# A change to a kernel

A Trainium2 kernel in Tile for eight cores. Each change is traced through the code before it is run; then its result is given, and at the end why.

## The inputs

From the reference program:

~~~python
D_MODEL = 2048
BATCH = 1
SEQ = 256
DEPTH = 2
HEAD_DIM = 128
N_HEADS = D_MODEL // HEAD_DIM
MIX_WIDTH = N_HEADS * HEAD_DIM
N_SB_HEADS = N_HEADS // 2
N_FOX_HEADS = N_HEADS - N_SB_HEADS
SB_WIDTH = N_SB_HEADS * HEAD_DIM
FOX_WIDTH = N_FOX_HEADS * HEAD_DIM
P_IN = 3 * SB_WIDTH + 4 * FOX_WIDTH + N_FOX_HEADS
D_FF = (11 * D_MODEL) // 4
N_EXPERTS = 8
TOP_K = 2
D_FF_EXPERT = D_MODEL // 2
BLOCK_Q = 128
N_QUERY_CHUNKS = 8
NORM_EPS = 1e-6
kernel_name = "hybrid_stickbreak_fox_moe_trunk"
_drawn_inputs = setup_float32
def setup_float32(seed: int = 0) -> dict:
    key = jax.random.key(0)
    ks = jax.random.split(key, 20)
    n_dense = (DEPTH + 1) // 2
    n_moe = DEPTH // 2
    nrm = jax.random.normal
    f32 = jnp.float32
    def gain(k, shape):
        return 1.0 + 0.02 * nrm(k, shape, f32)
    return {
        "x": nrm(ks[0], (BATCH, SEQ, D_MODEL), f32),
        "attn_norm": gain(ks[1], (DEPTH, D_MODEL)),
        "w_in": nrm(ks[2], (DEPTH, D_MODEL, P_IN), f32) * D_MODEL ** -0.5,
        "b_forget": 0.1 * nrm(ks[3], (DEPTH, N_FOX_HEADS), f32),
        "fox_q_norm": gain(ks[4], (DEPTH, HEAD_DIM)),
        "fox_k_norm": gain(ks[5], (DEPTH, HEAD_DIM)),
        "sb_out_norm": gain(ks[6], (DEPTH, SB_WIDTH)),
        "fox_out_norm": gain(ks[7], (DEPTH, FOX_WIDTH)),
        "w_out": nrm(ks[8], (DEPTH, MIX_WIDTH, D_MODEL), f32) * MIX_WIDTH ** -0.5,
        "ffn_norm": gain(ks[9], (DEPTH, D_MODEL)),
        "dense_w_gate": nrm(ks[10], (n_dense, D_MODEL, D_FF), f32) * D_MODEL ** -0.5,
        "dense_w_up": nrm(ks[11], (n_dense, D_MODEL, D_FF), f32) * D_MODEL ** -0.5,
        "dense_w_down": nrm(ks[12], (n_dense, D_FF, D_MODEL), f32) * D_FF ** -0.5,
        "router_w": nrm(ks[13], (n_moe, D_MODEL, N_EXPERTS), f32) * D_MODEL ** -0.5,
        "moe_w_gate": nrm(ks[14], (n_moe, N_EXPERTS, D_MODEL, D_FF_EXPERT), f32) * D_MODEL ** -0.5,
        "moe_w_up": nrm(ks[15], (n_moe, N_EXPERTS, D_MODEL, D_FF_EXPERT), f32) * D_MODEL ** -0.5,
        "moe_w_down": nrm(ks[16], (n_moe, N_EXPERTS, D_FF_EXPERT, D_MODEL), f32) * D_FF_EXPERT ** -0.5,
        "final_norm": gain(ks[17], (D_MODEL,)),
    }
def setup_float32(seed=0):
    import zlib
    import numpy as np
    out = dict(_drawn_inputs(seed))
    spreads = {}
    factors = {'fox_q_norm': 7.249, 'fox_k_norm': 4.584, 'fox_out_norm': 2.913, 'final_norm': 2.826}
    for name, (base, spread) in spreads.items():
        noise = np.random.default_rng([zlib.crc32(name.encode()), seed]).standard_normal(out[name].shape)
        drawn = base * np.exp(spread * noise) if base else spread * noise
        out[name] = __import__('jax').numpy.asarray(drawn.astype(out[name].dtype))
    for name, factor in factors.items():
        out[name] = (out[name] * factor).astype(out[name].dtype)
    return out
def setup_inputs():
    return {k: jnp.asarray(v).astype(jnp.bfloat16) for k, v in setup_float32(0).items()}
~~~

## The kernel

This version passes the check below. Parts that the changes do not touch are left out, as marked.

~~~python
import concourse.tile as tile
import concourse.bass as bass
from concourse import mybir
BF = mybir.dt.bfloat16
HF = mybir.dt.float16
F32 = mybir.dt.float32
ALU = mybir.AluOpType
ACT = mybir.ActivationFunctionType
AX = mybir.AxisListType
A8 = ("core_a", "core_b", "hbm")
GROUPS = [list(range(8))]
P = 128
EPS = 1e-6
SCALE = 128 ** -0.5
NEG = -30000.0
NX = 10
WARM = 6
ET = mybir.EngineType
MANUAL = {ET.PE}
CAP = 56
def input_shard_spec():
    return {
# ... lines 23 to 34 left out
        "moe_w_up": (None, A8, None, None),
        "moe_w_down": (None, A8, None, None),
    }
def kernel(tc, ins, outs):
# ... lines 39 to 46 left out
    with ExitStack() as st:
# ... lines 48 to 51 left out
        xn = cp.tile([P, 2, 256], BF, name="xn")
        gr0 = cp.tile([4, P], BF, name="gr0")
        gr = cp.tile([14, P], BF, name="gr")
        wf = cp.tile([P, 3, 2, 8], BF, name="wf")
        bfr = cp.tile([1, 2], BF, name="bfr")
        with nc.allow_non_contiguous_dma(reason="small"):
            nc.sync.dma_start(out=xn[:], in_=ins["x"][0, :, bass.ds(pid * 256, 256)].rearrange("(b p) c -> p b c", p=P))
            nc.scalar.dma_start(out=gr0[:], in_=ins["attn_norm"].rearrange("l (j p) -> (l j) p", p=P))
            nc.sync.dma_start(out=wf[:, 0], in_=ins["w_in"][0, bass.ds(pid * 256, 256), 7168:7176].rearrange("(j p) e -> p j e", p=P))
        nc.scalar.preload_act_table_set("natural_log_exp_and_others")
        def late_loads():
            with nc.allow_non_contiguous_dma(reason="small"):
                nc.scalar.dma_start(out=gr[0:4, :], in_=ins["ffn_norm"].rearrange("l (j p) -> (l j) p", p=P))
                nc.scalar.dma_start(out=gr[4:6, :], in_=ins["final_norm"].rearrange("(j p) -> j p", p=P))
                nc.scalar.dma_start(out=gr[6:8, :], in_=ins["sb_out_norm"][:, :])
                nc.scalar.dma_start(out=gr[8:10, :], in_=ins["fox_out_norm"][:, :])
                nc.scalar.dma_start(out=gr[10:12, :], in_=ins["fox_q_norm"][:, :])
                nc.scalar.dma_start(out=gr[12:14, :], in_=ins["fox_k_norm"][:, :])
                nc.scalar.dma_start(out=wf[:, 2], in_=ins["router_w"][0].rearrange("(j p) e -> p j e", p=P))
                nc.scalar.dma_start(out=bfr[:], in_=ins["b_forget"].rearrange("l o -> o l"))
        hist = []
        clock = [4.0]
        w_at = {}
        def wdma(key, cost, o, i, depth=3):
            d = nc.sync.dma_start(out=o, in_=i)
            clock[0] += cost
            w_at.setdefault(key, []).append(clock[0])
            if len(hist) >= depth:
                tc.add_manual_dep(d.ins, hist[-depth].ins.name, mybir.DependencyInfo(mybir.DependencyClass.Sync, mybir.DependencyReason.DATA), reason="throttle")
            hist.append(d)
        win = {}
        wout = {}
        def load_attn(l, tag):
            w = wp.tile([P, 16, 896], BF, name=f"win{l}", tag=tag)
            win[l] = w
            src = ins["w_in"][l].rearrange("(t p) c -> p t c", p=P)
            if l == 0:
                for k in range(16):
                    if k == 10:
                        with nc.allow_non_contiguous_dma(reason="small"):
                            nc.sync.dma_start(out=wf[:, 1], in_=ins["w_in"][1, bass.ds(pid * 256, 256), 7168:7176].rearrange("(j p) e -> p j e", p=P))
                    wdma("in0", 0.75, w[:, k:k + 1, :], src[:, k:k + 1, bass.ds(pid * 896, 896)], 5 if k > 5 else 4)
            else:
                for i, base in enumerate((3072, 4096, 0, 1024, 6144, 2048, 5120)):
                    for h in range(2):
                        wdma((l, i) if h == 0 else "in1", 1.5, w[:, 8 * h:8 * h + 8, i * P:(i + 1) * P], src[:, 8 * h:8 * h + 8, bass.ds(pid * P + base, P)])
            wo = wp.tile([P, 8, 2, 256], BF, name=f"wout{l}", tag=f"wout{l}")
            wout[l] = wo
            for j in range(2):
                for h in range(2):
                    wdma((l, h) if j + h < 2 else f"out{l}", 0.9, wo[:, 4 * h:4 * h + 4, j, :], ins["w_out"][l, j * 1024 + h * 512:j * 1024 + (h + 1) * 512, :].rearrange("(r p) c -> p r c", p=P))
        def split(key, o, i, n):
            step = 16 // n
            for k in range(n):
                wdma(key, 2.88e6 / n / 290e3, o[:, k * step:(k + 1) * step], i[:, k * step:(k + 1) * step], 2 if key == "dg" and k < 5 else 3)
        load_attn(0, "a")
        wgu = wp.tile([P, 16, 1408], BF, name="wgu", tag="c")
        split("dg", wgu[:, :, 0:704], ins["dense_w_gate"][0].rearrange("(t p) c -> p t c", p=P), 8)
        split("du", wgu[:, :, 704:1408], ins["dense_w_up"][0].rearrange("(t p) c -> p t c", p=P), 8)
        wd0 = wp.tile([P, 6, 2048], BF, name="wd0", tag="e")
        for t in range(5):
            for h in range(2):
                wdma("dd", 0.9, wd0[:, t, h * 1024:(h + 1) * 1024], ins["dense_w_down"][0, t * P:(t + 1) * P, h * 1024:(h + 1) * 1024])
        wdma("dd", 0.9, wd0[0:64, 5], ins["dense_w_down"][0, 640:704, :])
        load_attn(1, "f")
        ua = wp.tile([P, 7, 2, 1024], BF, name="ua", tag="a")
        ub = wp.tile([P, 2, 2, 1024], BF, name="ub", tag="wout0")
        uc = wp.tile([P, 10, 2, 1024], BF, name="uc", tag="c")
        ue = wp.tile([P, 6, 2048], BF, name="ue", tag="e")
        gsrc = ins["moe_w_gate"][0, 0].rearrange("(u t p) c -> p u t c", p=P, t=2)
        usrc = ins["moe_w_up"][0, 0].rearrange("(u t p) c -> p u t c", p=P, t=2)
        gu_ = [ua[:, k] for k in range(7)] + [ub[:, 0]]
        uu_ = [uc[:, k] for k in range(8)]
        du_ = [uc[:, 8 + k].rearrange("p t c -> p (t c)") for k in range(2)] + [ue[:, k] for k in range(6)]
        for k in range(8):
            for t in range(2):
                wdma("mg", 0.9, gu_[k][:, t], gsrc[:, k, t])
        for q in range(2):
            for k in range(8):
                wdma(f"mu{q}", 0.9, uu_[k][:, :, q * 512:(q + 1) * 512], usrc[:, k, :, q * 512:(q + 1) * 512], 3 - q)
        for k in range(8):
            for t in range(2):
                wdma("md", 0.9, du_[k][:, t * 1024:(t + 1) * 1024], ins["moe_w_down"][0, 0, k * P:(k + 1) * P, t * 1024:(t + 1) * 1024])
        g = nc.gpsimd
        ident = cp.tile([P, P], F32, name="ident")
        g.memset(ident[:], 0.0)
        g.affine_select(out=ident[:], in_=ident[:], compare_op=ALU.not_equal, fill=1.0, base=0, pattern=[[-1, P]], channel_multiplier=1)
        identb = cp.tile([P, P], BF, name="identb")
        nc.vector.tensor_copy(identb[:], ident[:])
        identh = cp.tile([P, P], HF, name="identh")
        nc.vector.tensor_copy(identh[:], ident[:])
        ones = cp.tile([P, P], F32, name="ones")
        nc.vector.memset(ones[:], 1.0)
        nones = cp.tile([P, P], HF, name="nones")
        nc.vector.memset(nones[:], -1.0)
        onesb = cp.tile([P, P], BF, name="onesb")
        nc.vector.memset(onesb[:], 1.0)
        ntri = cp.tile([P, P], HF, name="ntri")
        g.affine_select(out=ntri[:], in_=nones[:], compare_op=ALU.is_ge, fill=0.0, base=0, pattern=[[-1, P]], channel_multiplier=1)
        onesh = cp.tile([P, P], HF, name="onesh")
        nc.vector.memset(onesh[:], 1.0)
        triu = cp.tile([P, P], HF, name="triu")
        g.affine_select(out=triu[:], in_=onesh[:], compare_op=ALU.is_ge, fill=0.0, base=0, pattern=[[1, P]], channel_multiplier=-1)
        epsd = cp.tile([P, P], F32, name="epsd")
        nc.vector.tensor_scalar_mul(epsd[:], ident[:], 128 * EPS)
        zb = cp.tile([P, P], BF, name="zb")
        nc.vector.memset(zb[:], 0.0)
        nms = cp.tile([P, P], BF, name="nms")
        g.affine_select(out=nms[:], in_=zb[:], compare_op=ALU.is_gt, fill=NEG, base=0, pattern=[[1, P]], channel_multiplier=-1)
        nmf = cp.tile([P, P], BF, name="nmf")
        g.affine_select(out=nmf[:], in_=zb[:], compare_op=ALU.is_ge, fill=NEG, base=0, pattern=[[-1, P]], channel_multiplier=1)
        hids = [cp.tile([P, 8, P], HF, name=f"hid{b}") for b in range(2)]
        hidm = hids[0]
        for b in range(2):
            g.memset(hids[b][64:128, 5, :], 0.0)
        epst = cp.tile([P, 1], F32, name="epst")
        nc.vector.memset(epst[:], EPS)
        pj = tc.psum_pool(name="pj", bufs=1)
        mmp = [None]
        pjp = pj.__enter__()
        accs = [pjp.tile([P, 1024], F32, name=f"acc{b}") for b in range(2)]
        def ps(b, tag="mm", dt=F32):
            return (mmp[0] if tag == "mm" else mp).tile([P, 512 if dt == F32 else 1024], dt, name=f"ps_{tag}{b}", tag=f"{tag}{b}", bufs=2 if tag == "mm" else 1)
        def sb(shape, dt, name, tag=None, bufs=1):
            return ap_.tile(list(shape), dt, name=name, tag=tag or name, bufs=bufs)
        def w1(name, b, n=256):
            return sb([P, n], F32, f"{name}{b}", "w1", 10)
        def h5(name, b, dt=HF, n=256):
            return sb([P, n], dt, f"{name}{b}", "h5", 14)
        def big(name, b, shape, dt):
            return sb(shape, dt, f"{name}{b}", f"big{b}", 1)
        gn = cp.tile([P, 18], F32, name="gn")
        gqs = cp.tile([P, 2], F32, name="gqs")
        wfg = cp.tile([P, 2, 8], F32, name="wfg")
        bff = cp.tile([1, 2], F32, name="bff")
        bfo = cp.tile([P, 2], F32, name="bfo")
        def early_prep():
            gps = ps(0, "sm", BF)
            nc.tensor.transpose(gps[:, 0:4], gr0[:], identb[0:4, 0:4])
            nc.vector.tensor_copy(gn[:, 0:4], gps[:, 0:4])
# ... lines 192 to 206 left out
        msgs = [cp.tile([P, 140], F32, name=f"msg{b}") for b in range(2)]
        for b in range(2):
            nc.vector.memset(msgs[b][:, 128:140], 0.0)
        iota1 = cp.tile([P, P], F32, name="iota1")
        g.iota(iota1[:], pattern=[[1, P]], base=1, channel_multiplier=0, allow_small_or_imprecise_dtypes=True)
        hfin = [cp.tile([P, 2, P], F32, name=f"hfin{b}") for b in range(2)]
        hres = [cp.tile([P, 2, P], F32, name=f"hres{b}") for b in range(2)]
        flat = lambda t: t.rearrange("p j t -> p (j t)")
        def rsqrt(o, i, scale):
            nc.scalar.activation(o, i, ACT.Ln, bias=epst[:], scale=scale)
            nc.scalar.activation(o, o, ACT.Exp, scale=-0.5)
        MM = 0.066
        AGT = 3.2
        rbuf = [[cp.tile([P, 8, 140], F32, name=f"rb{b}{k}") for k in range(2)] for b in range(2)]
        cc = st.enter_context(tc.collective(replica_groups=GROUPS, shared_outs=[r[:] for rr in rbuf for r in rr], sems=NX * 2 + 6))
        turn = [0, 0]
        def exchange(b, mine, n, dt, **kw):
            k = turn[b]
            turn[b] += 1
            full = rbuf[b][k % 2]
            view = full[:].rearrange("p r f -> p (r f)")
            view = (view if dt == F32 else view.bitcast(HF))[:, 0:8 * n].rearrange("p (r f) -> p r f", r=8)
            sem = cc.sems[b * NX + k if k < NX else 2 * NX + 3 * b + k - NX]
            i = cc.remote_dma_broadcast_einops(view, mine, remote_sem=sem, **kw)
            cc.wait_inc(sem, i, acquire=[view])
            return view
        def allgather(b, mine, n, nm):
            return exchange(b, mine, n, mine.dtype, repeat="R p f -> S p R f")
        def hop(x=0.4):
            return ("lat", x, 0)
        threads = []
        fill = {}
        def spawn(b, gen):
            threads.append({"gen": gen, "b": b, "ready": clk[0], "kind": 0, "n": len(threads)})
        def wait_for(d, key):
            while key not in d:
                yield ("pe", 0, 0)
        def row_stats(b, src, h, wi):
# ... lines 245 to 251 left out
            if wi is not None:
                nm = 9
                for j in range(2):
                    if wi == 2:
                        nc.tensor.matmul(sps[:, 1:9], h[:, j, :], wfg[:, j, :], start=(j == 0), stop=(j == 1))
                    else:
                        nc.tensor.matmul(sps[:, 1:9], h[:, j * P:(j + 1) * P], wf[:, wi, j, :], start=(j == 0), stop=(j == 1))
            yield ("pe", 0.2, 0)
            yield hop(0.2)
            return sps, nm
        def send_norm(b, gi, wi, src=None):
            m = msgs[b]
            src = flat(hres[b][:]) if src is None else src
            msg = m[:, 0:128].bitcast(HF)
            for j in range(2):
                nc.vector.tensor_scalar_mul(msg[:, j * P:(j + 1) * P], src[:, j * P:(j + 1) * P], gn[:, gi + j:gi + j + 1])
            sps, nm = yield from row_stats(b, src, hres[b] if wi == 2 else msg, wi)
            nc.vector.tensor_copy(m[:, 128:128 + nm], sps[:, 0:nm])
            return allgather(b, m[:], 140, "rcv")
        def zero_acc(b):
            for i in range(8):
                nc.tensor.matmul(accs[b][:, i * P:(i + 1) * P], zb[:], zb[:], start=(i % 4 == 0), stop=False, skip_group_check=True)
        def touch_acc(b):
            for j in range(7):
                nc.tensor.matmul(accs[b][:, bass.ds(slot_to[j] * P, P)], zb[:], zb[:], start=True, stop=False, skip_group_check=True)
# ... lines 277 to 297 left out
            tps = ps(b, "at", HF)
# ... lines 299 to 313 left out
        def stats(b, rcv, n=9):
            s = sb([P, 12], F32, f"st{b}")
            nc.vector.tensor_reduce(out=s[:, 0:n], in_=rcv[:, :, 128:128 + n].rearrange("p r e -> p e r"), op=ALU.add, axis=AX.X)
            rstd = sb([P, 1], F32, f"rstd{b}")
            yield hop(0.3)
            rsqrt(rstd[:], s[:, 0:1], 1.0 / 2048)
            yield hop(0.6)
            return s, rstd
        def bcast(b, col, nm):
            dg = h5("dg", b, F32, P)
            nc.vector.tensor_scalar_mul(dg[:], ident[:], col)
            yield hop()
            bp = ps(b, "sm")
            nc.tensor.matmul(bp[:, 0:P], ones[:], dg[:], start=True, stop=True)
            yield ("pe", 0.3, 0)
            yield hop(0.2)
            R = sb([P, P], F32, f"{nm}{b}")
            nc.scalar.copy(R[:], bp[:, 0:P])
            return R
        def norm_side(b, rcv, st, n=9, then=None):
            st["s"], st["rstd"] = yield from stats(b, rcv, n)
            R = yield from bcast(b, st["rstd"][:], "R")
            yield hop(0.3)
            st["R"] = R
            if then is not None:
                yield from then(st["s"], st["rstd"])
        def ktiles(rcv):
            rb = rcv[:, :, 0:128].bitcast(HF)
            return lambda t: rb[:, t // 2, (t % 2) * P:(t % 2 + 1) * P]
# ... lines 343 to 367 left out
        def attention(l, b, rcv, cache):
# ... lines 369 to 402 left out
                z = ps(b, "at")
# ... lines 404 to 419 left out
            def sb_weights(z, sp):
                for kb in range(n):
                    for jb in range(kb, n):
                        nc.tensor.matmul(z[:, kb * P:(kb + 1) * P], (ntri if jb == kb else nones)[:], sp[:, jb * P:(jb + 1) * P], start=False, stop=(jb == n - 1), skip_group_check=True)
                wT = h5("wT", b)
                nc.scalar.activation(wT[:, 0:n * P], z[:, 0:n * P], ACT.Exp)
                return wT
            def fox_scores():
# ... lines 428 to 432 left out
                L = ps(b)
# ... lines 434 to 453 left out
            def gate(sg):
                nc.scalar.activation(sg[:], sg[:], ACT.Exp, scale=-1.0)
                yield hop()
                nc.vector.tensor_scalar_min(sg[:], sg[:], 1e18)
                yield hop(0.3)
                nc.scalar.activation(sg[:], sg[:], ACT.Ln, bias=1.0)
                nc.scalar.activation(sg[:], sg[:], ACT.Exp, scale=-1.0)
                yield hop(0.6)
                cache[b, "g"] = sg
            if l == 0:
# ... lines 464 to 479 left out
                sbqk = kv[:, 0:128].bitcast(HF).rearrange("p (a t) -> p a t", a=2)
                nc.vector.scalar_tensor_tensor(sbqk[:, 0, :], part(0), SCALE, R[:], ALU.mult, ALU.mult)
                yield hop(0.6)
                fsq = h5("fsq", b, BF)
# ... lines 484 to 498 left out
                for h in range(2):
                    nc.tensor.transpose(vps[:, h * P:(h + 1) * P], vT[:, h * P:(h + 1) * P], identh[:])
                yield ("pe", 2 * MM, 0)
                yield hop(0.2)
                v = kv[:, 384:512].bitcast(HF)
# ... lines 504 to 506 left out
                wT = sb_weights(*cache[b, "z"])
                yield ("pe", 2 * MM, 0)
            else:
                w = win[l]
                kt = ktiles(rcv)
                arr = w_at["in1"]
                def proj(o, m):
                    yield ("at", arr[m])
                    for t in range(16):
                        nc.tensor.matmul(o, w[:, t, m * P:(m + 1) * P], kt(t), start=(t == 0), stop=(t == 15))
                        if t % 8 == 7:
                            yield ("pe", 8 * MM)
                if b == 0:
                    yield from wait_for(caches[0], "done")
# ... lines 521 to 535 left out
                sbqk = kv[:, 0:128].bitcast(HF).rearrange("p (a t) -> p a t", a=2)
                nc.vector.scalar_tensor_tensor(sbqk[:, 0, :], qk[:, 0:P], SCALE, R[:], ALU.mult, ALU.mult)
                nc.vector.tensor_mul(sbqk[:, 1, :], qk[:, P:2 * P], R[:])
                cache[b, "k"] = sbqk
# ... lines 540 to 544 left out
                spawn(b, fox_scores())
                yield ("at", arr[6])
                for t in range(16):
                    nc.tensor.matmul(gv[:, P:3 * P], kt(t), w[:, t, 5 * P:7 * P], start=(t == 0), stop=(t == 15))
                    if t % 4 == 3:
                        yield ("pe", 8 * MM, 0 if t == 15 else 1)
                yield hop(0.2)
                v = kv[:, 384:512].bitcast(HF)
# ... lines 553 to 557 left out
                wT = sb_weights(*cache[b, "z"])
                yield ("pe", 2 * MM, 0)
                yield hop(0.2)
            cache[b] = True
            spawn(b, gate(sg))
            yield hop(0.5)
            oT = ps(b, "at")
            for kb in range(n):
                nc.tensor.matmul(oT[:, 0:P], cache[kb, "v"][:, 0:P], wT[:, kb * P:(kb + 1) * P], start=(kb == 0), stop=(kb == n - 1))
            yield ("pe", 2 * MM, 0)
            yield from wait_for(cache, (b, "p"))
            pb, ds = cache[b, "p"]
            pt = ps(b, "sm", HF)
            for kb in range(n):
                nc.tensor.transpose(pt[:, kb * P:(kb + 1) * P], pb[:, kb * P:(kb + 1) * P], identh[:])
            yield ("pe", 2 * MM, 0)
            yield hop(0.2)
            pT = h5("pT", b)
            nc.vector.tensor_copy(pT[:, 0:n * P], pt[:, 0:n * P])
            if l == 1:
                oss = ps(b)
            fill.pop(b, None)
            nc.tensor.matmul(oss[:, 0:P], ones[:], epsd[:], start=True, stop=False, skip_group_check=True)
            nc.tensor.matmul(oss[:, P:256], ones[:], ds[:], start=False, stop=False, skip_group_check=True)
            yield ("pe", 8 * MM, 0)
            for kb in range(n):
                nc.tensor.matmul(oT[:, P:2 * P], cache[kb, "v"][:, P:2 * P], pT[:, kb * P:(kb + 1) * P], start=(kb == 0), stop=(kb == n - 1))
            yield ("pe", 2 * MM, 0)
            yield hop(0.2)
            osq = h5("osq", b, BF)
            if b == 1:
                cache["done"] = True
            nc.scalar.activation(osq[:], oT[:, 0:256], ACT.Square)
            yield from wait_for(cache, (b, "g"))
            og = w1("og", b)
            nc.vector.tensor_scalar_mul(og[:, 0:P], oT[:, 0:P], gn[:, 10 + l:11 + l])
            nc.vector.scalar_tensor_tensor(og[:, P:256], oT[:, P:256], gn[:, 12 + l:13 + l], sg[:], ALU.mult, ALU.mult)
            yield hop()
            nc.tensor.matmul(oss[:, 0:256], onesb[:], osq[:], start=False, stop=True, skip_group_check=True)
            cache[b, "o"] = True
            yield ("pe", 2 * MM, 0)
            yield hop(0.2)
            ors = w1("ors", b)
            K = tc.keep_in_program_order if l == b == 1 else lambda i: i
            K(nc.scalar.activation(ors[:], oss[:, 0:256], ACT.Ln, scale=1.0 / 128))
            nc.scalar.activation(ors[:], ors[:], ACT.Exp, scale=-0.5)
            yield hop(0.8)
            om = h5("om", b)
            if l == 0 and b == 1:
                while turn[0] < 4:
                    yield ("pe", 0, 0)
            K(nc.vector.tensor_mul(om[:], og[:], ors[:]))
            orcv = allgather(b, om[:], 256, "orcv")
            hp = ps(b)
            fill[b + 2] = hp[:, 0:P]
            if l == b == 1:
                for _ in range(16):
                    nc.tensor.matmul(hp[:, 0:P], identb[:], identb[:], start=True, stop=True, skip_group_check=True)
            yield ("lat", 0.8 + AGT, 0)
            yield ("at", w_at[f"out{l}"][0], 0)
            w = wout[l]
            fill.pop(b + 2, None)
            for c in range(2):
                for t in range(16):
                    nc.tensor.matmul(hp[:, c * P:(c + 1) * P], w[:, t // 2, t % 2, c * P:(c + 1) * P], orcv[:, t // 2, (t % 2) * P:(t % 2 + 1) * P], start=(t == 0), stop=(t == 15))
                    if t % 8 == 7:
                        yield ("pe", 8 * MM, 0)
            cache["hp"] = l == 1 and b == 1
            if not cache["hp"]:
                del cache["hp"]
            yield hop(0.2)
            hf = flat(hres[b][:])
            nc.vector.tensor_add(hf, hp[:, 0:256], hf)
            yield hop()
        def act_group(b, gu, R, Ru, hid, nt, parts=P, done=None):
            m = parts
            N = nt * P
            f = lambda t: t.rearrange("p (a t) -> p a t", t=P)
            br = lambda r: r[0:m, :].unsqueeze(1).to_broadcast([m, nt, P])
            x = w1("gx", b)[0:m, 0:N]
            u = w1("gu", b)[0:m, 0:N]
            e = w1("ge", b)[0:m, 0:N]
            yield hop(0.2)
            nc.vector.tensor_mul(f(x), f(gu[0:m, 0:N]), br(R))
            nc.vector.tensor_mul(f(u), f(gu[0:m, N:2 * N]), br(Ru))
            yield hop(0.4)
# ... lines 644 to 655 left out
        def ffn_down(b, hid, kt, w, arr):
            ym = big("ym", b, [P, 8, 256], HF)
            for q in range(4):
                yield ("at", arr)
                yp = ps(b)
                for c in range(4):
# ... lines 662 to 664 left out
                    if c == 3:
                        dst = ym[:, 2 * q:2 * q + 2, :].rearrange("p s c -> p (s c)")
                        if q % 2 == 0:
                            nc.vector.tensor_copy(dst, yp[:])
                        else:
                            nc.scalar.copy(dst, yp[:])
                    yield ("pe", kt * MM)
            yield hop(0.7)
            yield from reduce_partials(b, ym, hres[b])
        def reduce_partials(b, ym, dst):
            yr = exchange(b, ym[:], 256, HF, rearrange="R p S f -> S p R f")
            yield ("lat", AGT + 1.3, 0)
            sp_ = ps(b, "sm")
            for r in range(8):
                nc.tensor.matmul(sp_[:, 0:256], identh[:], yr[:, r, :], start=(r == 0), stop=(r == 7))
            yield ("pe", 16 * MM, 0)
            yield hop(0.2)
            nc.vector.tensor_add(flat(dst[:]), sp_[:, 0:256], flat(hres[b][:]))
            yield hop(0.4)
        def dense(b, rcv):
# ... lines 685 to 689 left out
            def tile_(o, c, m, arr):
                yield ("at", arr)
                for t in range(16):
                    nc.tensor.matmul(o[:, c * P:(c + 1) * P], wgu[:, t, m * P:(m + 1) * P], kt(t), start=(t == 0), stop=(t == 15))
                    if t % 8 == 7:
                        yield ("pe", 8 * MM)
            def silu(src, m, n, parts=P):
                R = got["R"]
# ... lines 698 to 713 left out
                done.append(1)
            def mult(u, lo, m, n):
                o = 64 - lo
                nc.vector.tensor_mul(flat(hid[lo:lo + 64, m:m + n, :]), sg[lo:lo + 64, m * P:(m + n) * P], u[o:o + 64, :])
# ... lines 718 to 731 left out
            for m in range(2):
                yield from tile_(u1, m, 9 + m, u)
                if m == 0:
                    while len(done) < 3:
                        yield ("pe", 0)
                    mult(u0[:], 0, 0, 4)
                    mult(u0[:, P:512], 64, 0, 3)
            while len(done) < 4:
                yield ("pe", 0)
            yield hop(0.2)
            mult(u1[:, 0:256], 64, 3, 2)
            mult(u1[:, 0:P], 0, 4, 1)
            mult(u1[:, P:256], 0, 5, 1)
            yield ("lat", 0.8)
            yield from ffn_down(b, hid, 6, [wd0[:, t] for t in range(6)], w_at["dd"][-1])
        half, Ss, over = [], {}, []
        cnt = cp.tile([1, 3], F32, name="cnt")
        cnti = cp.tile([1, 1], mybir.dt.int32, name="cnti")
        def moe(b, rcv):
# ... lines 751 to 763 left out
            nm = sb([P, 8], F32, f"nm{b}")
            nc.vector.tensor_scalar(nm[:, 4:5], lg[:, bass.ds(pidv, 1)], m8[:, 1:2], rstd[:], ALU.is_ge, ALU.mult)
            yield ("pe", 0.1, 0)
            yield hop(0.2)
            nc.vector.tensor_copy(nm[:, 5:6], cps[:, 0:1])
            Pr = sb([P, CAP], HF, f"Pr{b}")
            nc.vector.tensor_scalar(Pr[:], iota1[:, 0:CAP], nm[:, 5:6], nm[:, 4:5], ALU.is_equal, ALU.mult)
            yield hop(0.5)
            nc.vector.reduce_max(cnt[:, b:b + 1], cps[0:1, 8:16], axis=AX.X)
            mT = big("mT", b, [P, 16, CAP], HF)
            if b == 0:
                nc.gpsimd.memset(hidm[:].rearrange("p t (b c) -> p t b c", c=64)[:, :, :, CAP:64], 0.0)
            for i in range(2):
                gp = ps(b)
                for t in range(8):
                    k = i * 8 + t
                    nc.tensor.matmul(gp[:, t * CAP:(t + 1) * CAP], mt[:, k // 2, (k % 2) * P:(k % 2 + 1) * P], Pr[:], start=True, stop=True)
                yield ("pe", 4 * MM, 0)
                dst = mT[:, 8 * i:8 * i + 8, :].rearrange("p t c -> p (t c)")
                if i == 1:
                    nc.vector.tensor_copy(dst, gp[:, 0:8 * CAP])
                else:
                    nc.scalar.copy(dst, gp[:, 0:8 * CAP])
            Ss[b] = sb([P, P], HF, f"S{b}")
            nc.gpsimd.memset(Ss[b][:], 0.0)
            def gates():
                nc.vector.tensor_scalar_mul(nm[:, 0:1], m8[:, 0:1], -1.0)
# ... lines 791 to 793 left out
                yield hop(0.3)
                nc.vector.scalar_tensor_tensor(gt[:], lg[:], m8[:, 1:2], ex[:], ALU.is_ge, ALU.mult, accum_out=nm[:, 1:2])
                nc.vector.reciprocal(nm[:, 2:3], nm[:, 1:2])
                nc.vector.tensor_mul(nm[:, 3:4], gt[:, bass.ds(pidv, 1)], nm[:, 2:3])
                Pg = sb([P, CAP], HF, f"Pg{b}")
                nc.vector.tensor_scalar(Pg[:], iota1[:, 0:CAP], nm[:, 5:6], nm[:, 3:4], ALU.is_equal, ALU.mult)
                yield hop(1.0)
                tps = ps(b, "sm", HF)
                nc.tensor.transpose(tps[0:CAP, 0:P], Pg[:], identh[:])
                yield ("pe", MM, 0)
                yield hop(0.2)
                nc.vector.tensor_copy(Ss[b][b * 64:b * 64 + CAP, :], tps[0:CAP, 0:P])
            spawn(b, gates())
            yield ("lat", 0.8)
            hid = hids[b]
            w8 = lambda t: t.rearrange("p (a t) -> p a t", t=CAP)
            for q in range(2):
                gu = ps(b)
                for i, w in enumerate((gu_, uu_)):
                    for c in range(4):
                        yield ("at", w_at[f"mu{q}"][7] if i else w_at["mg"][15])
                        if b == 0 and c == 1:
                            yield from wait_for(caches[1], "hp")
                        ft = q * 4 + c
                        for t in range(16):
                            nc.tensor.matmul(gu[:, (i * 4 + c) * CAP:(i * 4 + c + 1) * CAP], w[t // 2][:, t % 2, ft * P:(ft + 1) * P], mT[:, t, :], start=(t == 0), stop=(t == 15))
                        yield ("pe", 16 * MM / 2)
                def act(q, gu):
                    K = lambda i: i
                    if b == 0:
                        yield from wait_for(Ss, 1)
                        K = tc.keep_in_program_order
# ... lines 826 to 829 left out
                    e, u = e[:, 0:n], u[:, 0:n]
                    K(nc.scalar.activation(e, gu[:, 0:n], ACT.Exp, scale=-1.0))
                    K(nc.vector.tensor_copy(u, gu[:, n:2 * n]))
                    yield hop(0.4)
                    nc.vector.tensor_scalar_min(e, e, 1e18)
                    nc.vector.tensor_mul(u, gu[:, 0:n], u)
                    yield hop(0.3)
                    nc.scalar.activation(e, e, ACT.Ln, bias=1.0)
                    nc.scalar.activation(e, e, ACT.Exp, scale=-1.0)
                    yield hop(0.8)
                    nc.vector.tensor_mul(hidm[:, 4 * q:4 * q + 4, b * 64:b * 64 + CAP], w8(u), w8(e))
                    yield hop(0.4)
                    half.append((b, q))
                spawn(b, act(q, gu))
            if b == 0:
                return
            nc.vector.tensor_max(cnt[:, 2:3], cnt[:, 0:1], cnt[:, 1:2])
            nc.vector.tensor_copy(cnti[:], cnt[:, 2:3])
            ym = [big("ym", j, [P, 8, 256], HF) for j in range(2)]
            yn = rbuf[b][(turn[b] - 1) % 2][:].rearrange("p r f -> p (r f)").bitcast(HF)[:, 0:2048]
            yp = []
            def down(q, ts):
                for t in ts:
                    src = du_[t].rearrange("p (s j c) -> p s j c", j=2, c=P)[:, q % 2 * 4:q % 2 * 4 + 4, q // 2, :]
                    nc.tensor.matmul(yp[q][:].rearrange("p (s c) -> p s c", c=P), hidm[:, t, :], src, start=(t == 0), stop=(t == 7))
            def scatter(q):
                for b_ in range(2):
                    sc = ps(b_, "at")
                    for c in range(4):
                        nc.tensor.matmul(sc[:, c * P:(c + 1) * P], yn[:, q * 512 + c * P:q * 512 + (c + 1) * P], Ss[b_][:], start=True, stop=True)
                    dst = ym[q // 2][:, q % 2 * 4:q % 2 * 4 + 4, b_ * P:(b_ + 1) * P]
                    src = sc[:].rearrange("p (s c) -> p s c", c=P)
                    if b_ == 0:
                        nc.vector.tensor_copy(dst, src)
                    else:
                        nc.scalar.copy(dst, src)
            while not {(0, 0), (1, 0)} <= set(half):
                yield ("pe", 0)
            for q in range(4):
                yield ("at", w_at["md"][15])
                yp.append(ps(q // 2))
                down(q, range(4))
                yield ("pe", 16 * MM)
            over.append(nc.values_load(cnti[0:1, 0:1], min_val=0, max_val=P))
            while len(half) < 4:
                yield ("pe", 0)
            fin = {}
            for q in range(4):
                down(q, range(4, 8))
                yield ("pe", 16 * MM)
                if q % 2 == 0:
                    nc.vector.tensor_copy(yn[:, q * 512:(q + 1) * 512], yp[q][:])
                else:
                    nc.scalar.copy(yn[:, q * 512:(q + 1) * 512], yp[q][:])
                if q > 0:
                    scatter(q - 1)
                    yield ("pe", 8 * MM)
                if q == 2:
                    spawn(b, finish(0, ym[0], fin))
            fill[9] = ps(0)[:, 0:P]
            yield ("lat", 0.7, 0)
            scatter(3)
            yield ("pe", 8 * MM)
            yield from finish(1, ym[1], fin)
            fill.clear()
            yield from store(fin)
        def finish(j, ym, fin):
            yr = exchange(j, ym[:], 256, HF, rearrange="R p S f -> S p R f")
            yield ("lat", 0.7 + AGT, 0)
            if j == 1:
                yield from wait_for(fin, "t")
            sp_ = ps(j, "sm")
            for r in range(8):
                nc.tensor.matmul(sp_[:, 0:256], identh[:], yr[:, r, :], start=(r == 0), stop=(r == 7))
            yield ("pe", 16 * MM, 0)
            yield hop(0.2)
            h = w1("hf", j)
            for b in range(2):
                nc.vector.tensor_add(h[:, b * P:(b + 1) * P], sp_[:, b * P:(b + 1) * P], hres[b][:, j, :])
            yield hop(0.5)
            hg = h5("fhg", j)
            nc.vector.tensor_scalar_mul(hg[:], h[:], gn[:, 8 + j:9 + j])
            sq = h5("sq", j, BF)
            fin[j, "q"] = sq
            nc.scalar.activation(sq[:], h[:], ACT.Square)
            yield hop(0.3)
            m = msgs[j]
            tps = ps(j, "at", HF)
            for b in range(2):
                nc.tensor.transpose(tps[:, b * P:(b + 1) * P], hg[:, b * P:(b + 1) * P], identh[:])
            fin["t"] = True
            yield ("pe", 0.15, 0)
            yield hop(0.2)
            nc.vector.tensor_copy(m[:, 0:128].bitcast(HF)[:, 0:256], tps[:, 0:256])
            n = 128
            if j == 1:
                n = 130
                sps = ps(0, "sm")
                for b in range(2):
                    for i in range(2):
                        nc.tensor.matmul(sps[:, b:b + 1], fin[i, "q"][:, b * P:(b + 1) * P], onesb[:, 0:1], start=(i == 0), stop=(i == 1))
                yield ("pe", 0.15, 0)
                yield hop(0.2)
                nc.scalar.copy(m[:, 128:130], sps[:, 0:2])
            fin[j] = allgather(j, m[:, 0:n], n, "rcv")
        def store(fin):
            yield ("lat", 0.4 + AGT, 0)
            s = sb([P, 12], F32, "st0")
            nc.vector.tensor_reduce(out=s[:, 0:2], in_=fin[1][:, :, 128:130].rearrange("p r e -> p e r"), op=ALU.add, axis=AX.X)
            yield hop(0.3)
            r = sb([P, 2], F32, "rf")
            rsqrt(r[:], s[:, 0:2], 1.0 / 2048)
            yield hop(0.6)
            for b in range(2):
                o = big("o", b, [P, 8, 256], BF)
                for i in range(2):
                    r4 = slice(4 * i, 4 * i + 4)
                    for j in range(2):
                        nc.vector.tensor_scalar_mul(o[:, r4, j * P:(j + 1) * P], fin[j][:, r4, b * 64:(b + 1) * 64].bitcast(HF), r[:, b:b + 1])
                    nc.sync.dma_start(out=out[0, b * P:(b + 1) * P, i * 1024:(i + 1) * 1024], in_=o[:, r4].rearrange("p r c -> p (r c)"))
        def moe_dense(b):
            rcv = yield from send_norm(b, 6, 2)
            kt = ktiles(rcv)
            hid = hids[b]
            s, rstd = yield from stats(b, rcv)
            lg = sb([P, 8], F32, f"lg{b}")
            nc.vector.tensor_scalar_mul(lg[:], s[:, 1:9], rstd[:])
            m8 = sb([P, 8], F32, f"m8{b}")
            nc.vector.max(m8[:], lg[:])
            gt = sb([P, 8], F32, f"gt{b}")
            nm = sb([P, 8], F32, f"nm{b}")
            nc.vector.tensor_scalar_mul(nm[:, 0:1], m8[:, 0:1], -1.0)
            ex = sb([P, 8], F32, f"ex{b}")
            nc.scalar.activation(ex[:], lg[:], ACT.Exp, bias=nm[:, 0:1])
            nc.vector.scalar_tensor_tensor(gt[:], lg[:], m8[:, 1:2], ex[:], ALU.is_ge, ALU.mult, accum_out=nm[:, 1:2])
            nc.vector.reciprocal(nm[:, 2:3], nm[:, 1:2])
            nc.vector.scalar_tensor_tensor(nm[:, 3:4], gt[:, bass.ds(pidv, 1)], nm[:, 2:3], rstd[:], ALU.mult, ALU.mult)
            R = yield from bcast(b, rstd[:], "R")
            Ru = yield from bcast(b, nm[:, 3:4], "Ru")
            for q in range(4):
                gu = ps(b)
                for i, w in enumerate((gu_, uu_)):
                    for c in range(2):
                        mt = q * 2 + c
                        for t in range(16):
                            nc.tensor.matmul(gu[:, (i * 2 + c) * P:(i * 2 + c + 1) * P], w[t // 2][:, t % 2, mt * P:(mt + 1) * P], kt(t), start=(t == 0), stop=(t == 15))
                yield from act_group(b, gu, R[:], Ru[:], flat(hid[:, 2 * q:2 * q + 2, :]), 2)
            ym = big("ym", b, [P, 8, 256], HF)
            for q in range(4):
                yp = ps(b)
                for c in range(4):
                    for t in range(8):
                        nc.tensor.matmul(yp[:, c * P:(c + 1) * P], du_[t][:, (q * 4 + c) * P:(q * 4 + c + 1) * P], hid[:, t, :], start=(t == 0), stop=(t == 7))
                nc.vector.tensor_copy(ym[:, 2 * q:2 * q + 2, :].rearrange("p s c -> p (s c)"), yp[:])
            yield from reduce_partials(b, ym, hfin[b])
        def final(b):
            rcv = yield from send_nat(b, hfin[b], 8, None)
            yield ("lat", 0.4 + AGT, 0)
            s, rstd = yield from stats(b, rcv, 1)
            o = big("o", b, [P, 8, 256], BF)
            nc.vector.tensor_scalar_mul(o[:, 0:4], rcv[:, 0:4, 0:128].bitcast(HF), rstd[:])
            nc.scalar.activation(o[:, 4:8], rcv[:, 4:8, 0:128].bitcast(HF), ACT.Copy, scale=rstd[:])
            nc.sync.dma_start(out=out[0, b * P:(b + 1) * P, :], in_=o[:].rearrange("p r c -> p (r c)"))
# ... lines 993 to 995 left out
        def block(b):
            if b == 0:
                touch_acc(0)
                early_prep()
            tp_ = ps(b, "at", BF)
            for j in range(2):
                nc.tensor.transpose(tp_[:, j * P:(j + 1) * P], xn[:, b, j * P:(j + 1) * P], identb[:])
# ... lines 1003 to 1005 left out
            if b == 1:
                late_loads()
                zero_acc(0)
                touch_acc(1)
                zero_acc(1)
                wp_ = ps(1, "at")
                for k in range(WARM):
                    nc.tensor.matmul(wp_[:, 0:P], identb[:], identb[:], start=True, stop=True)
            for l in range(2):
                if l == 1:
                    rcv = yield from send_norm(b, 2, 1)
                yield ("lat", 0.4 + AGT + l)
                yield from attention(l, b, rcv, caches[l])
                if l == 0:
                    rcv = yield from send_norm(b, 4, None)
                else:
                    rcv = yield from send_nat(b, hres[b], 6, 2)
                yield ("lat", 0.4 + AGT - (0.9 if l == b == 1 else 0), 0 if l else 1)
                yield from (dense if l == 0 else moe)(b, rcv)
        with tc.manual_schedule(engines=MANUAL):
            clk = [0.0]
            for b in range(2):
                spawn(b, block(b))
            while threads:
                ok = [t for t in threads if t["ready"] <= clk[0] + 1e-9]
                if not ok:
                    nxt = min(t["ready"] for t in threads)
                    if fill:
                        for _ in range(int((nxt - clk[0]) * 0.9 / MM)):
                            nc.tensor.matmul(fill[min(fill)], identb[:], identb[:], start=True, stop=True, skip_group_check=True)
                    clk[0] = nxt
                    continue
                t = min(ok, key=lambda t: (t["kind"], turn[t["b"]], t["b"], t["n"]))
                try:
                    kind, x, *cls = next(t["gen"])
                except StopIteration:
                    threads.remove(t)
                    continue
                t["kind"] = cls[0] if cls else 1
                if kind == "pe":
                    clk[0] += x
                    t["ready"] = clk[0] + (0.1 if x == 0 else 0)
                elif kind == "lat":
                    t["ready"] = clk[0] + x
                else:
                    t["ready"] = max(clk[0], x)
        with tc.If(over[0] > CAP):
            for b in range(2):
                for _ in moe_dense(b):
                    pass
                for _ in final(b):
                    pass
~~~

## The check

Each version is built for the chip and then run in the instruction-level simulator with its race detector on. The run must end, and the outputs must be finite and agree with the reference within bounds. A version can fail by a data race, a semaphore race, a deadlock, NaN or inf, wrong values, a read of memory that it has not written, or a refusal by the build. The simulator fills memory that was never written with NaN and refuses most reads of bytes that still belong to an earlier tile. Tile gives a tile its slot at its first write; tiles of one tag take their slots in the order in which the code first writes them, while other ready work may be reordered; a deadlock over slots is found when the kernel is built.

## Change 1, to the kernel above

~~~diff
--- before.py
+++ after.py
@@ -131,7 +131,7 @@
                 wdma(f"mu{q}", 0.9, uu_[k][:, :, q * 512:(q + 1) * 512], usrc[:, k, :, q * 512:(q + 1) * 512], 3 - q)
         for k in range(8):
             for t in range(2):
-                wdma("md", 0.9, du_[k][:, t * 1024:(t + 1) * 1024], ins["moe_w_down"][0, 0, k * P:(k + 1) * P, t * 1024:(t + 1) * 1024])
+                wdma("md", 0.9, du_[k][:, t * 1024:(t + 1) * 1024], ins["moe_w_down"][0, 0, k * P:(k + 1) * P, t * 1024:(t + 1) * 1024], 2)
         g = nc.gpsimd
         ident = cp.tile([P, P], F32, name="ident")
         g.memset(ident[:], 0.0)
@@ -613,7 +613,7 @@
             if l == b == 1:
                 for _ in range(16):
                     nc.tensor.matmul(hp[:, 0:P], identb[:], identb[:], start=True, stop=True, skip_group_check=True)
-            yield ("lat", 0.8 + AGT, 0)
+            yield ("lat", AGT + (-0.2 if l == b == 1 else 0.8), 0)
             yield ("at", w_at[f"out{l}"][0], 0)
             w = wout[l]
             fill.pop(b + 2, None)
@@ -854,7 +854,7 @@
                     nc.tensor.matmul(yp[q][:].rearrange("p (s c) -> p s c", c=P), hidm[:, t, :], src, start=(t == 0), stop=(t == 7))
             def scatter(q):
                 for b_ in range(2):
-                    sc = ps(b_, "at")
+                    sc = ps(b_, "at" if q < 3 else "mm")
                     for c in range(4):
                         nc.tensor.matmul(sc[:, c * P:(c + 1) * P], yn[:, q * 512 + c * P:q * 512 + (c + 1) * P], Ss[b_][:], start=True, stop=True)
                     dst = ym[q // 2][:, q % 2 * 4:q % 2 * 4 + 4, b_ * P:(b_ + 1) * P]
@@ -886,10 +886,10 @@
                     yield ("pe", 8 * MM)
                 if q == 2:
                     spawn(b, finish(0, ym[0], fin))
-            fill[9] = ps(0)[:, 0:P]
             yield ("lat", 0.7, 0)
             scatter(3)
             yield ("pe", 8 * MM)
+            fill[9] = ps(1)[:, 0:P]
             yield from finish(1, ym[1], fin)
             fill.clear()
             yield from store(fin)
@@ -938,14 +938,14 @@
             nc.vector.tensor_reduce(out=s[:, 0:2], in_=fin[1][:, :, 128:130].rearrange("p r e -> p e r"), op=ALU.add, axis=AX.X)
             yield hop(0.3)
             r = sb([P, 2], F32, "rf")
-            rsqrt(r[:], s[:, 0:2], 1.0 / 2048)
-            yield hop(0.6)
+            nc.gpsimd.tensor_scalar(r[:], s[:, 0:2], 2048 * EPS, -0.5, ALU.add, ALU.pow)
+            yield hop(0.4)
             for b in range(2):
                 o = big("o", b, [P, 8, 256], BF)
                 for i in range(2):
                     r4 = slice(4 * i, 4 * i + 4)
                     for j in range(2):
-                        nc.vector.tensor_scalar_mul(o[:, r4, j * P:(j + 1) * P], fin[j][:, r4, b * 64:(b + 1) * 64].bitcast(HF), r[:, b:b + 1])
+                        nc.vector.tensor_scalar(o[:, r4, j * P:(j + 1) * P], fin[j][:, r4, b * 64:(b + 1) * 64].bitcast(HF), r[:, b:b + 1], 2048 ** 0.5, ALU.mult, ALU.mult)
                     nc.sync.dma_start(out=out[0, b * P:(b + 1) * P, i * 1024:(i + 1) * 1024], in_=o[:, r4].rearrange("p r c -> p (r c)"))
         def moe_dense(b):
             rcv = yield from send_norm(b, 6, 2)
@@ -1031,7 +1031,7 @@
                 if not ok:
                     nxt = min(t["ready"] for t in threads)
                     if fill:
-                        for _ in range(int((nxt - clk[0]) * 0.9 / MM)):
+                        for _ in range(int((nxt - clk[0]) * (0.9 if turn[1] < 4 else 0.5) / MM)):
                             nc.tensor.matmul(fill[min(fill)], identb[:], identb[:], start=True, stop=True, skip_group_check=True)
                     clk[0] = nxt
                     continue
~~~

### Trace

1. Hunks in order.
- (a) The `"md"` loads gain the depth argument 2. This touches `hist`, the SP queue and the tiles `uc` and `ue`.
- (b) The "lat" yield after the `orcv` exchange becomes `AGT - 0.2` = 3.0 for `l == b == 1`, and stays 4.0 otherwise. It touches the order of PE emission.
- (c) `scatter(3)` takes tag `mm0`/`mm1` in place of `at0`/`at1`.
- (d) `fill[9]` is now `ps(1)`, taken after `scatter(3)`, where it was `ps(0)` before the wait.
- (e) `store` computes `r` on GpSimd with add and pow, and its hop shrinks to 0.4.
- (f) The final multiply gains a second scalar, the immediate `2048 ** 0.5`.
- (g) The filler count uses 0.5 instead of 0.9 once `turn[1] >= 4`.

2. Hunk (a). `wdma` does `if len(hist) >= depth: tc.add_manual_dep(d.ins, hist[-depth].ins.name, ...)`, then appends. Can depth 2 make a cycle?
- The first md load follows `mu1` number 8 and waits for `mu1` number 7. The second waits for `mu1` number 8. The last (16th) waits for md number 14. Every target is earlier in the same SP program, so each edge points backwards.
- A slot wait on `ue` (tag "e") needs the reads of `wd0`, which are PE work of layer 0. No md load feeds that work.
- `clock[0] += cost` does not use the depth, so every `w_at` value is as before. The destinations are the same 16 halves, 1024 columns each. The only effect is fewer loads in flight.

3. Hunk (b). Can PE now wait for something whose producer sits behind it on PE?
- The `hp` matmuls read `orcv` and `wout[1]`. The local send `allgather(b, om[:], 256, "orcv")` is emitted before the yield. `om` needs `og` and `ors`, whose PE producers (`oT`, `oss`) are also emitted earlier.
- All eight cores run this one program, so each peer's send also precedes its own `hp` matmuls. An early position costs stall time, and no cycle appears.
- `wait_for(caches[1], "hp")` in `moe(0)` is a Python condition set after those matmuls are emitted. It is satisfied about 1 µs earlier on the model clock.

4. Could the earlier arrival of block 1 upset slots?
- `mm0` and `mm1` have two slots each, `hp` is `ps(1)` and `moe(0)` draws from `mm0`, so the two blocks do not compete there.
- `yp` needs `mm0` tiles. The loop `while not {(0, 0), (1, 0)} <= set(half)` holds `yp` back until both q = 0 activations are emitted.
- `yp[1]` then needs the slot of `gu` for (0, 1). The printed readers of `gu` are a ScalarE Exp, a VectorE copy and a VectorE multiply on that `gu`. Its matmuls are earlier on PE. Those readers need no PE instruction after `yp[1]`.
- `act(0, q)` still waits for `Ss` to hold 1, so its kept-order instructions come after the kept `Ln` and `tensor_mul` of `attention(1, 1)`, as before. Part of `act` is left out; its printed lines show no dependence on the shifted time.

5. Receive buffers. Let k be `turn[1]` when `finish(1)` sends. `yn` is `rbuf[1][(k - 1) % 2]`.
- Exchange k lands in the other buffer, and exchange k+1 lands on `yn`. A peer sends k+1 only after it has exchange k from every core.
- The local send of k reads `ym[1]`, which `scatter(3)` completes through its two copies after its matmuls have read `yn`. The chain holds whichever PSUM bank the scatter uses.
- Buffer `rbuf[0]` follows the same rule through `ym[0]`, finished by `scatter(0)` and `scatter(1)`, which hunk (c) leaves alone. Exchange counts and semaphore indices are unchanged.

6. Hunk (c), slots by hand. `ps(b, "mm")` gives [P, 512] fp32, one 2 KiB bank.
- `mm0` order: `yp[0]`, `yp[1]`, then `sc` for b_ = 0. `sc` needs the slot of `yp[0]`, whose last reader is the VectorE copy at q = 0, emitted long before.
- `mm1` order: `yp[2]`, `yp[3]`, then `sc` for b_ = 1. It takes the slot freed by the VectorE copy of `yp[2]` at q = 2.
- Middle trip q = 2: `down(2, range(4, 8))`, copy, then `scatter(1)`, still on `at`. Last trip q = 3: `down`, ScalarE copy of `yp[3]`, `scatter(2)` on `at`.
- Four matmuls at `c * P` fill columns 0 to 511 of `sc`, each with `start=True, stop=True`. The Trainium skill's PSUM page says a first matmul clears bits over the whole bank and leaves the data. None of these four accumulates, so earlier columns keep their values.
- The banks total 2 + 2 + 1 + 1 + 1 + 1 = 8, unchanged, since tags and `bufs` are the same.

7. Does a skipped `at` use break `finish(0)`? Its `tps = ps(0, "at", HF)` now follows `scatter(2)` on `at0` instead of possibly `scatter(3)`. The VectorE copy of that `sc` releases the slot, and it waits on nothing later on PE. `finish(1)` likewise takes `at1` after the ScalarE copy of `scatter(2)`.

8. Hunk (d). `fill[9]` gets its slot at its first filler matmul.
- It is the next tile for `mm1` after the slot of `yp[2]` went to `sc`, so it takes the slot of `yp[3]`, released by the ScalarE copy emitted at q = 3. The copy of `sc` reads the other `mm1` bank, so filler and copy sit in different banks.
- No `mm` tile is requested again before `fill.clear()`. `finish` uses `sm` and `at` only. If no filler is issued, the tile is never written and never read, so no slot or NaN follows.
- During the 0.7 wait no key 9 exists. Filler code guards with `if fill:`, so `min(fill)` is not taken of an empty dict.

9. Hunk (e), operands. `s[:, 0:2]` is written by `nc.vector.tensor_reduce` and read by GpSimd. Both `s` and `r` are SBUF fp32 on 128 partitions, so the ban on GpSimd in PSUM does not apply.
- The positional order (out, in, scalar, scalar, op, op) matches the `nc.vector.tensor_scalar` calls in `moe`.
- Cross-engine order VectorE to GpSimd to VectorE rests on tile dependencies. The preceding Pool write of other partitions is not an input here; each Q7 core reads its own 16 partitions, written by VectorE.
- Whether pow is offered on GpSimd, the Trainium skill does not say. This stays a small build risk.

10. Arithmetic of (e) and (f). Old: (s/2048 + EPS)^-0.5. New: `r` = (s + 2048·EPS)^-0.5, then multiplied by 2048^0.5. Since s + 2048·EPS = 2048·(s/2048 + EPS), the product is the same.
- s is a sum of squares plus 0.002048, hence positive, so pow gives a finite value.
- The multiply takes a fp16 view, a [P, 1] fp32 scalar and an immediate. The skill states VectorE computes in fp32, so the intermediate is not rounded to bf16. Both columns of `r` are written before use, and both `j` and `r4` halves are scaled.
- The instruction has one SBUF tensor input, so the hang involving two inputs from different quadrants is not met. The `moe_dense` path uses `final`, which keeps its own scaling and does not read `r`.

11. Hunk (g). `turn[1]` is a Python integer at build time. The count only sets how many filler matmuls go into `fill[min(fill)]`. Once `turn[1] >= 4`, that region is either a scratch tile or `hp[:, 0:P]`, whose real group restarts with `start=(t == 0)`. Fewer fillers cannot alter a sum; if `int` gives 0 nothing is emitted.

12. Weighing. No certain fault was found. The riskiest new access is the reuse of `mm1` by `scatter(3)` and then by `fill[9]`; for `scatter(3)` it is closed by the VectorE copy of `yp[2]` at q = 2, and for `fill[9]` by `nc.scalar.copy(yn[:, q * 512:(q + 1) * 512], yp[q][:])` for q = 3, emitted before both. The remaining doubt is a refusal of pow on GpSimd, then a slot cycle in unprinted lines from the shifted emission order. The forecast is that the version passes.

Verdict before the run: it passes the check (chance of passing: 88 in 100).

### Result

The version was refused by the build.

~~~text
AssertionError: tensor_scalar on nc.gpsimd: op0=add and op1=pow must each be one of bypass, add, subtract, mult, max, min, is_equal, is_gt, is_ge, is_le, is_lt, the Pool engine's TENSOR_SCALAR op set (neuron-cc: NCC_IXCG966 "Instruction engine check failed (Pool)"; a bit-vector op pair is a Vector-engine-only form there, NCC_IBIR766). not_equal and the bit-vector ops run on nc.vector.tensor_scalar; divide, pow, mod and abs_max on neither engine's tensor_scalar
~~~

## Trying a fix

The message refuses a `tensor_scalar` on `nc.gpsimd` with op0=add and op1=pow. The only printed call of that form is the new `r` line in `store`. Step 9 left open whether pow is offered there; the message settles it: add is in the Pool set, pow is not, and neither engine's `tensor_scalar` takes pow. Moving the line to `nc.vector` would therefore fail too. A repair has to supply the power -0.5 by another operation. `rsqrt` does so with Ln and Exp and gives (s/2048 + EPS)^-0.5. The new `2048 ** 0.5` only compensated for `r` = (s + 2048·EPS)^-0.5, so it must leave with pow, or outputs would be about 45.25 times too large. No other printed `tensor_scalar` uses pow.

~~~diff
--- before.py
+++ after.py
@@ -939,6 +939,6 @@
             yield hop(0.3)
             r = sb([P, 2], F32, "rf")
-            nc.gpsimd.tensor_scalar(r[:], s[:, 0:2], 2048 * EPS, -0.5, ALU.add, ALU.pow)
-            yield hop(0.4)
+            rsqrt(r[:], s[:, 0:2], 1.0 / 2048)
+            yield hop(0.6)
             for b in range(2):
                 o = big("o", b, [P, 8, 256], BF)
@@ -946,5 +946,5 @@
                     r4 = slice(4 * i, 4 * i + 4)
                     for j in range(2):
-                        nc.vector.tensor_scalar(o[:, r4, j * P:(j + 1) * P], fin[j][:, r4, b * 64:(b + 1) * 64].bitcast(HF), r[:, b:b + 1], 2048 ** 0.5, ALU.mult, ALU.mult)
+                        nc.vector.tensor_scalar_mul(o[:, r4, j * P:(j + 1) * P], fin[j][:, r4, b * 64:(b + 1) * 64].bitcast(HF), r[:, b:b + 1])
                     nc.sync.dma_start(out=out[0, b * P:(b + 1) * P, i * 1024:(i + 1) * 1024], in_=o[:, r4].rearrange("p r c -> p (r c)"))
         def moe_dense(b):
~~~

No pow remains, and `store` again matches the passing kernel in operations and scale; its tiles and their sizes are unchanged. The other hunks stay: load depth, the earlier `hp` matmuls, `scatter(3)` on `mm0`/`mm1`, `fill[9]` on `mm1`, and fewer fillers. The refusal came before the schedule was checked, so a slot cycle or race from the new emission order could still show. Steps 3 to 8 find none in the printed lines, so passing is likely. Chance of passing: 90 in 100.

The patched version passed the check.

The run confirms that the build no longer refuses the kernel and that outputs agree with the reference; the patched version was not run on a chip. The patch cures the fault for the check. It gives up the part of the change in `store`: `r` on GpSimd, the second scalar and the 0.4 hop. The other hunks stay and passed together, so none is proven alone. No other printed line needs mending.

## Why change 1 failed

The deciding rule comes from the build's message: each of the two ops of a `tensor_scalar` is checked against the op set of the engine that runs it. Operand shapes, memories and emission order play no part. Before the change, `rsqrt` protected these lines: it takes the power as ScalarE `ACT.Ln` and `ACT.Exp` and divides by 2048 itself, so the final multiply needed only `r`.

On a chip. The build refuses this version, so no program exists and nothing reaches a chip.

The trace in hindsight. Step 9 went wrong. It reached the right line and raised the right question, then left it as "a small build risk", and step 12 still forecast a pass. What it compared was the argument order "(out, in, scalar, scalar, op, op)" with the `nc.vector.tensor_scalar` calls in `moe`. Those calls use `ALU.is_ge, ALU.mult` and `ALU.is_equal, ALU.mult` on another engine, so they support neither pow nor Pool.

The printed code gave a warning: before the change `ALU.pow` occurs nowhere in it, and every inverse square root shown goes through `ACT.Ln` and `ACT.Exp`, even where it costs two ScalarE instructions. That raises the doubt without proving the refusal; the rule itself comes from the message.

Step 10's algebra is correct but describes an instruction that is never built. The findings on `mm1`, the md throttle and the fillers are consistent with the patched version, which keeps those hunks and passed.

To carry over. When a change moves an operation to `nc.gpsimd.tensor_scalar`, check op0 and op1 separately against the Pool set in the message; `ALU.pow` is outside it, and the message excludes pow on the Vector engine's `tensor_scalar` as well.
